# A change to a kernel

A Trainium2 kernel in raw Bass. Each change is traced through the code before it is run; then its result is given, and at the end why.

## The inputs

From the reference program:

~~~python
D_MODEL = 2048
BATCH = 1
SEQ = 256
DEPTH = 2
DEC_BATCH = 8
DEC_SEQ = 1
PAST_LEN = 2048
PAGE_SIZE = 128
N_A_LAYERS = DEPTH // 2
N_B_LAYERS = DEPTH - N_A_LAYERS
RMS_EPS = 1e-6
D_POOL = D_MODEL
POOL_WINDOWS = (2, 4, 8, 16)
N_POOL_GROUPS = len(POOL_WINDOWS)
POOL_GROUP_DIM = D_POOL // N_POOL_GROUPS
POOL_STATE = max(POOL_WINDOWS) - 1
HEAD_DIM = 128
DIL_PATTERNS = ((128, 1), (512, 4), (2048, 16))
N_DIL_GROUPS = len(DIL_PATTERNS)
HEADS_PER_GROUP = D_MODEL // 256
N_KV_HEADS = HEADS_PER_GROUP // 2
KV_DIM = N_KV_HEADS * HEAD_DIM
DIL_BLOCK = 128
MAX_WINDOW = max(w for w, _ in DIL_PATTERNS)
N_MEM = 256
MEM_HEADS = 4
MEM_HEAD_DIM = 128
MEM_DIM = MEM_HEADS * MEM_HEAD_DIM
D_FF = -(-8 * D_MODEL // (3 * 256)) * 256
kernel_name = 'yoco_pool_dilated_mem_decoder_step'
~~~

The reference program's inputs, by name, type and shape:

~~~text
x_prompt: float32 [1, 256, 2048]
x_sample: float32 [8, 1, 2048]
mem_prompt: float32 [1, 256, 2048]
state_pool: float32 [1, 8, 15, 2048]
cache_win_k: float32 [8, 2048, 4, 128]
cache_win_v: float32 [8, 2048, 4, 128]
cache_mem_k: float32 [2, 8, 256, 4, 128]
cache_mem_v: float32 [2, 8, 256, 4, 128]
norm_mix: float32 [2, 2048]
norm_mem_q: float32 [2, 2048]
norm_mem_kv: float32 [2, 2048]
norm_ffn: float32 [2, 2048]
pool_w_in: float32 [1, 2048, 2048]
pool_w_group: float32 [1, 4, 512, 512]
pool_scale: float32 [1, 2048]
pool_w_out: float32 [1, 2048, 2048]
norm_kv: float32 [2048]
w_k_shared: float32 [2048, 512]
w_v_shared: float32 [2048, 512]
dil_w_q: float32 [1, 2048, 3072]
dil_w_o: float32 [1, 1024, 2048]
mem_w_q: float32 [2, 2048, 512]
mem_w_k: float32 [2, 2048, 512]
mem_w_v: float32 [2, 2048, 512]
mem_w_o: float32 [2, 512, 2048]
ffn_w_gate: float32 [2, 2048, 5632]
ffn_w_up: float32 [2, 2048, 5632]
ffn_w_down: float32 [2, 5632, 2048]
norm_final: float32 [2048]
~~~

## The kernel

This version passes the check below. Parts that the changes do not touch are left out, as marked.

~~~python
from contextlib import ExitStack
import numpy as np
import concourse.bass as bass
from concourse import mybir
F32 = mybir.dt.float32
F32R = mybir.dt.float32r
ALU = mybir.AluOpType
ACT = mybir.ActivationFunctionType
AX = mybir.AxisListType
P = 128
D = 2048
DC = D // P
# ... lines 13 to 34 left out
PHASES = [
    ("memload0", 0, 2), ("memload1", 0, 1), ("xload", 0, 1), ("memload2", 0, 1),
    ("memv0", 4, 1), ("memk0", 4, 2), ("memv1", 4, 1), ("memk1", 4, 2),
# ... lines 38 to 46 left out
N0, G0 = {}, {}
# ... lines 48 to 58 left out
CACHED = [(("mem", 0), 7), (("mem", 1), 8), (("x", 0), 11), (("x", 1), 12), (("x", 2), 13), (("state", 0), 14)]
# ... lines 60 to 71 left out
GEN = {"memkv0": 0, "mix0": 1, "memq0": 2, "ffn0": 3, "kv": 4, "mix1": 5, "memq1": 6, "ffn1": 7}
# ... lines 73 to 78 left out
XHI = {"memkv0": 0, "mix0": 1}
# ... lines 80 to 82 left out
STAT = {"mem": 1, "mix0": 2, "memq0": 3, "ffn0": 4, "kv": 5, "memq1": 6, "ffn1": 7, "final": 8}
def trunk(nc, a, o):
    (y_p, y_s, pool_p, pool_s, wk_p, wv_p, k_s, v_s, mem_k_p, mem_v_p) = o
    ctx = ExitStack()
    with ctx:
        def sb(name, shape, dt=F32):
            return ctx.enter_context(nc.sbuf_tensor(name, shape, dt))
        def sem(name):
            return ctx.enter_context(nc.semaphore(name))
# ... lines 92 to 97 left out
        kx = sb("kx", [P, 2 * BLK])
# ... lines 99 to 123 left out
        memT = kx[:, :].rearrange("p (m t) -> p m t", m=DC)
# ... lines 125 to 161 left out
        S = tmp[:, 0:1152]
# ... lines 163 to 180 left out
        acc = ctx.enter_context(nc.psum_tensor("acc", [P, 4, 512], F32))
# ... lines 182 to 186 left out
        turned = sem("turned")
        acc_free = sem("acc_free")
# ... lines 189 to 195 left out
        xhi_ready, rows_summed, diag_ready = sem("xhi_ready"), sem("rows_summed"), sem("diag_ready")
        silu_ready = sem("silu_ready")
        zeros_ready = sem("zeros_ready")
# ... lines 199 to 264 left out
        def cached(key, j=0):
            s = CACHED_SLOT[key]
            if key[0] == "mem":
# ... lines 268 to 282 left out
        def load_cached(eng, key):
            kind, i = key
            done = cached_in[CACHED_SLOT[key]]
            if kind == "mem":
# ... lines 287 to 308 left out
        def landed(eng, n, half, more=0):
# ... lines 310 to 316 left out
        def output_item(k):
# ... lines 318 to 320 left out
            banks = ab if c == 1 else acc
# ... lines 322 to 326 left out
        def _(eng):
# ... lines 328 to 362 left out
            load_cached(eng, ("mem", 0))
            load_cached(eng, ("mem", 1))
# ... lines 365 to 392 left out
        def _(eng):
# ... lines 394 to 421 left out
            def side_copy(k, out):
                eng.wait_ge(side_turned, k + 1)
                rows, width = out.shape
                nc.scalar.copy(out, ab[0:rows, 0:2, :].rearrange("p b c -> p (b c)")[:, 0:width]).then_inc(side_free, 1)
            def copy_item(g, out, in_):
                eng.wait_ge(acc_free, g)
                nc.scalar.copy(out, in_).then_inc(acc_free, 1)
            def gain_column(gen, m):
                return GAIN["kv"][0] + m if gen == "kv" else GAIN[gen[:-1]][int(gen[-1])] + m
            def squares(gen, j, g):
                q = SQ0[gen]
                eng.wait_ge(acc_free, g + 1)
# ... lines 434 to 436 left out
            def high_tiles(gen, m0, g=None):
                if g is not None:
                    eng.wait_ge(acc_free, g + 1)
# ... lines 440 to 451 left out
            def memory_keys_turned(l, b):
                eng.wait_ge(kt_ready, KT0[f"m{l}"] + b + 1)
                src = ab[:, 0:2, :] if b < 4 else acc[:, 2 * (G0[f"mq{l}"] % 2):2 * (G0[f"mq{l}"] % 2) + 2, :]
                nc.scalar.copy(KTm(b).rearrange("p h j -> p (h j)"), src.rearrange("p b c -> p (b c)")).then_inc(kt_free, 1)
            def memory_queries(l):
# ... lines 457 to 460 left out
                root(STAT[f"memq{l}"])
# ... lines 462 to 464 left out
            def mem_attention(l):
# ... lines 466 to 471 left out
                def samples_exp(q):
                    softmax_exp([(PsM[:, q, :], acc[:, sc + q, 0:TP], 16 + q, 20 + q)])
# ... lines 474 to 479 left out
                    memory_keys_turned(l, b)
                head_exp(2)
                head_exp(3)
                upto(mo + 2)
                samples_exp(0)
                samples_exp(1)
            def ffn(l):
                for part in range(3):
                    n, g, turns = N0[f"f{l}g{part}"], G0[f"f{l}g{part}"], PARTS[part] // 2
                    def turn(i):
                        hi(n + 2, 4 * i)
                        if part == 0 and isinstance(i, int):
                            root(STAT[f"ffn{l}"])
                            nc.scalar.preload_act_table(ACT.Silu)
                        hi(n + 3, 4 * i)
                        eng.wait_ge(acc_free, 2 * i + (g + 1))
                        nc.scalar.activation(siluF, gateF, ACT.Silu).then_inc(silu_ready, 1)
                        hi(n + 4, 4 * i)
                        hi(n + 5, 4 * i)
                    upto(n + 1)
                    if part == 0:
                        turn(0)
                    with eng.Fori(1 if part == 0 else 0, turns) as i:
                        turn(i)
                    if part < 2:
                        nd = N0[f"f{l}d{part}"]
                        with eng.Fori(0, 4) as i:
                            for j in range(4):
                                hi(nd + 2 + j, 4 * i)
                        at[0] = nd + 18
                    else:
                        at[0] = n + 4 * turns + 2
            def rows_sum(key, c):
                cached_landed(eng, key)
                if c:
                    eng.wait_ge(rows_summed, c)
                nc.scalar.activation(ab[:, :, :].rearrange("p b c -> p (b c)"), cached(key), ACT.Square,
                                     accum_out=ssqc[:, c:c + 1]).then_inc(rows_summed, 1)
            def x_rows_sum(c, half):
                cached_landed(eng, ("x", c))
                eng.wait_ge(rows_summed, 2 + 2 * c + half)
                nc.scalar.activation(ab[:, 2:4, :].rearrange("p b c -> p (b c)"),
                                     cached(("x", c))[:, half * 1024:(half + 1) * 1024], ACT.Square,
                                     accum_out=ssqc[:, 2 + 2 * half + c:3 + 2 * half + c]).then_inc(rows_summed, 1)
            def high_x(gen, m, src, width):
                c = GAIN[gen[:-1]][0 if gen == "memkv0" else int(gen[-1])] + m
                return nc.scalar.activation(xs[:, m, 0, 0:width], src, ACT.Copy, scale=gains[:, c:c + 1]).then_inc(xhi_ready, 1)
            eng.dma_start(ident[:, :], a["c_ident"]).then_inc(ident_in, 16)
            for j, name in enumerate(("norm_mem_kv", "norm_mix", "norm_mem_q", "norm_ffn")):
                eng.dma_start(gain_rows[32 * j:32 * (j + 1), 0:P], a[name].rearrange("l (m p) -> (l m) p", p=P)).then_inc(gains_in, 16)
            for j, name in enumerate(("norm_kv", "norm_final")):
# ... lines 531 to 539 stand in the diff
            for m in range(DC):
                if m == 8:
                    eng.wait_ge(acc_free, G0["memload2"] + 1)
# ... lines 543 to 550 stand in the diff
            eng.wait_ge(rows_summed, 2)
            nc.scalar.activation(stdc[:, 0:2], ssqc[:, 0:2], ACT.Sqrt, bias=eps[:, :], scale=1.0 / D).then_inc(std_ready, 1)
            for m in range(DC):
                c = GAIN["memkv"][1] + m
                nc.scalar.activation((hA, hB)[m // 8][:, m % 8, 0, 0:TP], memT[:, m, :], ACT.Copy,
                                     scale=gains[:, c:c + 1]).then_inc(high_ready, 1)
            upto(N0["memk0"] + 1)
            eng.wait_ge(std_ready, STAT["mem"] + 1)
            for c in range(2):
                for half in range(2):
                    x_rows_sum(c, half)
                upto(N0["memk0"] + 2 + c)
            upto(N0["memv1"])
            eng.wait_ge(half_used, 2 * (N0["memk0"] + 4))
            for m in range(DC):
                high_x("mix0", m, x[:, m, :], T)
                if m % 4 == 3 and m < 12:
                    upto(N0["memv1"] + 1 + m // 4)
            upto(N0["win"] + 2)
            root(STAT["mix0"])
            upto(N0["grp"] + 1)
            for gi in range(4):
                upto(N0["grp"] + gi + 2)
                for j in range(2):
                    g = G0["grp"] + 2 * gi + j
                    eng.wait_ge(half_used, 2 * (N0["grp"] + gi) + 1 + j)
                    eng.wait_ge(acc_free, g)
                    for m in range(2):
                        c = GAIN["scale"][0] + 4 * gi + 2 * j + m
                        last = nc.scalar.activation(zF[:, 2 * gi + j, m, :], acc[:, 2 * (g % 2) + m, 0:T], ACT.Copy, scale=gains[:, c:c + 1])
                    last.then_inc(acc_free, 1)
            for j in range(8):
                upto(N0["wout"] + 2 * j + 3)
                high_tiles("memq0", 2 * j, G0["wout"] + j)
            memory_queries(0)
            mem_attention(0)
            high_items("ffn0", 0)
            ffn(0)
            for q in range(4):
                upto(N0["f0d2"] + 3 * q + 4)
                for j in range(2):
                    high_tiles("kv", 4 * q + 2 * j, G0["f0d2"] + 2 * q + j)
            upto(N0["ksh"] + 2)
            root(STAT["kv"])
            upto(N0["vsh"] + 3)
            side_copy(SIDE["kt"], stage)
            upto(N0["dq"])
            side_copy(SIDE["kt"] + 1, stage2[0:TS, 0:MEMD])
            for m in range(0, DC, 2):
                if m % 8 == 0:
                    eng.wait_ge(half_used, 2 * (N0["vsh"] + 3 + m // 8))
# ... lines 602 to 616 left out
            def dil_keys(b):
                if b in (0, 3):
                    eng.wait_ge(s_ready, NH_MEM + (NH - 2 if b == 0 else NH))
                for part in range(2):
                    g = gk + 2 * b + part
                    eng.wait_ge(turned, TURN0["dk"] + 2 * b + part + 1)
                    if part:
                        nc.scalar.copy(KTb(b)[:, :, P].rearrange("p (g k) -> p g k", g=NG),
                                       KT[:, :, TP + b].rearrange("p (o k) -> p o k", o=1).to_broadcast([P, NG, KVH]))
                    copy_item(g, KTb(b)[:, 6 * part:6 * part + 6, 0:P],
                              acc[:, 2 * (g % 2):2 * (g % 2) + 2, :].rearrange("p b (s c) -> p (b s) c", c=P)[:, 0:6, :])
# ... lines 628 to 652 left out
            root(STAT["final"], 0, 3)
            for k in range(1, 6, 2):
                eng.wait_ge(turned, TURN0["y"] + k + 1)
# ... lines 656 to 660 left out
        def _(eng):
# ... lines 662 to 666 left out
            def item_free(g, more=0):
                if g >= 2:
                    eng.wait_ge(acc_free, more + (g - 1))
            def products(out, s, col, tile, first, last):
                hi_, lo_ = tile
                w_hi, w_lo = whi[:, s, col:col + P], wlo[:, s, col:col + P]
                mm(out, w_hi, hi_, start=first, stop=False)
                mm(out, w_hi, lo_, start=False, stop=False)
                return mm(out, w_lo, hi_, start=False, stop=last)
            def xtile(k, width=T):
                return xs[:, k, 0, 0:width], xs[:, k, 1, 0:width]
            def htile(k, width=T):
                h, k = (hA, k) if k < 8 else (hB, k - 8)
                return h[:, k, 0, 0:width], h[:, k, 1, 0:width]
            def xs_wait(gen):
                return lambda k: eng.wait_ge(xs_ready, 16 * GEN[gen] + k + 1)
            def h_wait(base):
                return lambda k: eng.wait_ge(h_ready, base + k // 2 + 1) if k % 2 == 0 else None
            def pair_item(n, g, nb, tile, ready=None, nmore=0, gmore=0, width=T, after_first=None, halves=None):
                item_free(g, gmore)
                for i in range(nb):
                    for k in range(8):
                        if k % 4 == 0:
                            block_ready(n + i, k // 4, nmore)
                        if ready is not None:
                            ready(8 * i + k)
                        for m in range(2):
                            last = products(acc[:, 2 * (g % 2) + m, 0:width], (n + i) % NSPLIT, k * 256 + m * P,
                                            tile(8 * i + k, width), i == k == 0, i == nb - 1 and k == 7)
                        if k % 4 == 3:
                            last.then_inc(half_used, 1)
                            if halves is not None and 2 * i + k // 4 in halves:
                                halves[2 * i + k // 4]()
                    if i == 0 and after_first is not None:
                        after_first()
            def pair_phase(name, items, nb, tile, ready=None, width=T, after_first=None):
                for j in range(items):
                    pair_item(N0[name] + nb * j, G0[name] + j, nb, tile, ready if j == 0 else None, width=width,
                              after_first=after_first if j == 0 else None)
            def pair_loop(name, turns, items, tile, ready=None):
                with eng.Fori(0, turns) as i:
                    for j in range(items):
                        pair_item(N0[name] + 2 * j, G0[name] + j, 2, tile, ready if j == 0 else None,
                                  nmore=2 * items * i, gmore=items * i)
            def quad_item(n, g, nb, tile, ready, after_first=None):
                for i in range(nb):
                    block_ready(n + i, 1)
                    for m in range(4):
                        if i == 0 and m % 2 == 0:
                            item_free(g + m // 2)
                        for k in range(4):
                            if m == 0 and ready is not None:
                                ready(4 * i + k)
                            last = products(acc[:, 2 * ((g + m // 2) % 2) + m % 2, 0:T], (n + i) % NSPLIT,
# ... lines 721 to 727 stand in the diff
                    s = (n + i) % NSPLIT
                    for k in range(4):
                        if k % 2 == 0:
                            eng.wait_ge(hi_ready, 2 * (n + i) + k // 2 + 1)
                        if ready is not None:
                            ready(4 * i + k)
                        w_hi = whi[:, s, k * 512:(k + 1) * 512]
                        for c in range(2):
                            x_hi, x_lo = (part[:, c * P:(c + 1) * P] for part in (tile or xtile)(4 * i + k))
                            mm(acc[:, 2 * (g % 2) + c, :], x_hi, w_hi, start=i == k == 0, stop=False)
                            mm(acc[:, 2 * (g % 2) + c, :], x_lo, w_hi, start=False, stop=False)
                    for k in range(4):
                        if k % 2 == 0:
                            eng.wait_ge(lo_ready, 2 * (n + i) + k // 2 + 1)
                        w_lo = wlo[:, s, k * 512:(k + 1) * 512]
                        for c in range(2):
                            x_hi = (tile or xtile)(4 * i + k)[0][:, c * P:(c + 1) * P]
# ... lines 745 to 751 stand in the diff
                    eng.wait_ge(side_free, k)
                for rows, j, n, src in parts:
                    last = nc.tensor.transpose(ab[0:rows, j // 4, (j % 4) * P:(j % 4) * P + n],
                                               src, ident[0:src.shape[0], 0:src.shape[0]])
                last.then_inc(side_turned, 1)
            def turn_item(g, parts):
                item_free(g)
                for rows, j, n, src in parts:
                    last = nc.tensor.transpose(acc[0:rows, 2 * (g % 2) + j // 4, (j % 4) * P:(j % 4) * P + n],
                                               src, ident[0:src.shape[0], 0:src.shape[0]])
                last.then_inc(turned, 1)
            def row_statistics(k, d, samples):
                eng.wait_ge(diag_ready, d)
                for c in range(2):
                    last = mm(ab[:, 3, c * P:(c + 1) * P], ones[:, :], sq_flat[:, c * P:(c + 1) * P], start=True, stop=True)
                if samples:
                    last = mm(ab[:, 3, TP:T], ones[:, :], ssq[:, 0, 0:TS], start=True, stop=True)
                last.then_inc(stat_ready, 1)
            def statistics(k):
                eng.wait_ge(sq_added, 7 * (k - 2))
                for m in range(2):
                    last = mm(ab[:, 3, 0:T], ones[:, :], ssq[:, m, :], start=m == 0, stop=m == 1)
                last.then_inc(stat_ready, 1)
            def final_statistics(of, first):
                for c in range(3):
                    tn = P if c < 2 else TS
                    for m in range(2):
                        last = mm(ab[0:tn, 3, 300 + c:301 + c], of[:, m, c * P:c * P + tn], ones[:, 0:1],
                                  start=first and c == m == 0, stop=not first and m == 1, skip_group_check=True)
                return last
            def mem_attention(l):
                n, g = N0[f"mq{l}"], G0[f"mq{l}"]
                h0, k0 = H0[f"m{l}"], KT0[f"m{l}"]
                sc, vo = 2 * (g % 2), 2 * ((g + 1) % 2)
                def scores(h):
                    eng.wait_ge(acc_free, g + h // 2 + 1)
                    if h == 0:
                        eng.wait_ge(kt_free, k0 + 4)
                    if h >= 2:
                        eng.wait_ge(e_ready, E0[f"m{l}"] + h - 1)
                    for q in range(2):
                        last = mm(ab[:, h % 2, q * TP:(q + 1) * TP], qm[:, h, q * P:(q + 1) * P], mKT[:, l, h, :],
                                  start=True, stop=True)
                    last.then_inc(s_ready, 1)
                def turn_probabilities(h):
                    following(eng, p_ready)
                    for k in range(2):
                        for q in range(2):
                            last = nc.tensor.transpose(ab[:, 2, k * TP + q * P:k * TP + (q + 1) * P],
                                                       Pm[:, h % 2, q, k * P:(k + 1) * P], ident[:, :])
                    last.then_inc(t_ready, 1)
                def weigh(h):
# ... lines 804 to 806 left out
                    out = acc[:, vo + 1, 0:TP] if h % 2 else ab[:, 3, 0:TP]
# ... lines 808 to 810 left out
                def turn_keys(b):
                    key = (f"mk{l}", b // 2)
                    cached_landed(eng, key)
                    if b == 4:
                        eng.wait_ge(acc_free, g + 1)
# ... lines 816 to 818 left out
                    for h in range(NH_MEM):
                        for k in range(2):
                            j = 2 * h + k
                            dst = (ab[:, j // 4] if b < 4 else acc[:, sc + j // 4])[:, (j % 4) * P:(j % 4 + 1) * P]
                            last = nc.tensor.transpose(dst, rows[:, b % 2, k, h * P:(h + 1) * P], ident[:, :])
                    last.then_inc(kt_ready, 1)
                def sample_scores(q):
                    eng.wait_ge(qz_ready, l + 1)
                    eng.wait_ge(kt_free, k0 + TS)
                    for h in range(NH_MEM):
                        for b in range(4 * q, 4 * q + 4):
                            r = 32 * (b % 4)
                            last = mm(acc[r:r + NH_MEM, sc + q, 0:TP], QzM[:, b, h, :], KTm(b)[:, h, :],
# ... lines 832 to 839 left out
                def sample_values(q, between=None):
# ... lines 841 to 843 left out
                    for k in range(2):
                        for h in range(NH_MEM):
                            for b in range(4 * q, 4 * q + 4):
                                rows = cached((f"mv{l}", b // 2)).rearrange("p (b k c) -> p b k c", b=2, k=2)
                                r = 32 * (b % 4)
                                last = mm(acc[r:r + NH_MEM, vo + q, 0:P], PTzM[:, k, b, h, :],
# ... lines 850 to 857 left out
                pair_item(n, g, 2, xtile, xs_wait(f"memq{l}"), after_first=lambda: statistics(STAT[f"memq{l}"]),
# ... lines 859 to 880 left out
            def dil_scores(h):
                a_, hh, kv = (h // 2) % 2, h % 2, h // 2
                eng.wait_ge(acc_free, G0["dq"] + 3 * (h // 2) + 3)
# ... lines 884 to 911 left out
            def dil_sample_scores(q):
                eng.wait_ge(acc_free, gk + 8 * q + 8)
# ... lines 914 to 945 left out
            def dil_turn_outputs(q):
                following(eng, os_ready)
                nc.tensor.transpose(acc[:, q, 0:P], Os[:, q, :], ident[:, :]).then_inc(t_ready, 1)
            def dil_last():
                dil_scores(6)
                dil_turn_keys(0)
                dil_scores(7)
                dil_turn_keys(1)
                dil_turn_keys(2)
                dil_turn(6)
                dil_turn_keys(3)
                dil_out(6)
                dil_turn_keys(4)
                dil_turn(7)
                dil_sample_scores(0)
                dil_out(7)
                dil_turn_keys(5)
                dil_turn_keys(6)
                dil_turn_samples(0)
                dil_turn_keys(7)
                dil_sample_scores(1)
                dil_sample_values(0)
                dil_turn_samples(1)
                dil_turn_outputs(0)
                dil_sample_values(1)
                dil_turn_outputs(1)
            eng.wait_ge(ones_ready, 1)
            for i in range(12):
                mm(acc[:, 3, 0:P], ones[:, :], ones[:, :], start=True, stop=True)
            eng.wait_ge(ident_in, 16)
            eng.wait_ge(zeros_ready, 1)
            def turn_memory(g, c, j):
                cached_landed(eng, ("mem", c))
                turn_item(g, [(P, m, P, cached(("mem", c))[:, (8 * j + m) * P:(8 * j + m + 1) * P]) for m in range(8)])
            turn_memory(G0["memload0"], 0, 0)
            turn_memory(G0["memload0"] + 1, 0, 1)
            turn_memory(G0["memload1"], 1, 0)
            eng.wait_ge(gains_in, GAINS_IN)
            turn_item(G0["xload"], [(P, 0, P, gain_rows[:, 0:P]), (P, 1, 48, gain_rows[0:48, P:2 * P])])
            turn_memory(G0["memload2"], 1, 1)
            def turn_memory_keys(l):
                eng.wait_ge(acc_free, G0[f"memk{l}"] + 2)
                side_turn(SIDE["mk"] + l, [(P, 4 * c + h, P, mKT[:, l, h, c * P:(c + 1) * P])
                                           for c in range(2) for h in range(NH_MEM)])
            def turn_x(i):
                c, j = divmod(i, 2)
                cached_landed(eng, ("x", c))
                side_turn(SIDE["xt"] + i, [(P, m, P, cached(("x", c))[:, (8 * j + m) * P:(8 * j + m + 1) * P]) for m in range(8)])
            def turn_x_samples():
                cached_landed(eng, ("x", 2))
                side_turn(SIDE["xs"], [(P, m, 2 * TS, cached(("x", 2))[:, m * P:(m + 1) * P]) for m in range(8)])
            def turn_state(j):
# ... lines 998 to 1004 stand in the diff
                      halves={0: lambda: turn_x(3), 1: lambda: turn_state(0), 2: lambda: turn_state(1)})
            value_phase("memv1", htile, lambda k: eng.wait_ge(low_ready, k + 1), lambda: turn_memory_keys(0))
            pair_phase("memk1", 2, 2, htile, width=TP)
            pair_item(N0["win"], G0["win"], 2, xtile, xs_wait("mix0"),
                      after_first=lambda: row_statistics(STAT["mix0"], 2, True), halves={0: lambda: turn_memory_keys(1)})
            for j in range(1, 8):
                pair_item(N0["win"] + 2 * j, G0["win"] + j, 2, xtile)
            for gi in range(4):
                quad_item(N0["grp"] + gi, G0["grp"] + 2 * gi, 1, lambda k, gi=gi: htile(4 * gi + k), h_wait(2 * gi))
            def new_rows(j):
                return [(23, m, P, ut[:, 8 * j + m, :]) for m in range(8)]
            for j in range(8):
                pair_item(N0["wout"] + 2 * j, G0["wout"] + j, 2, htile, h_wait(H0["z"]) if j == 0 else None,
                          halves={0: lambda: side_turn(SIDE["ut"], new_rows(0)), 1: lambda: side_turn(SIDE["ut"] + 1, new_rows(1))}
                          if j == 0 else None)
            def ffn(l):
                for part in range(3):
                    g_, d_ = f"f{l}g{part}", f"f{l}d{part}"
                    turns = PARTS[part] // 2
                    if part == 0:
                        pair_item(N0[g_], G0[g_], 2, xtile, xs_wait(f"ffn{l}"), after_first=lambda: statistics(STAT[f"ffn{l}"]))
                        pair_item(N0[g_] + 2, G0[g_] + 1, 2, xtile)
                        with eng.Fori(1, turns) as i:
                            for j in range(2):
                                pair_item(N0[g_] + 2 * j, G0[g_] + j, 2, xtile, nmore=4 * i, gmore=2 * i)
                    else:
                        pair_loop(g_, turns, 2, xtile)
                    base = H0[f"f{l}"] + sum(PARTS[:part]) // 2
                    if part < 2:
                        pair_loop(d_, 4, 2, htile, h_wait(base))
                    else:
                        for q in range(4):
                            quad_item(N0[d_] + 3 * q, G0[d_] + 2 * q, 3, htile, h_wait(base) if q == 0 else None)
            def mem_layer(l):
                mem_attention(l)
                eng.wait_ge(h_ready, H0[f"m{l}"] + 5)
                for i in range(4):
                    quad_item(N0[f"mo{l}"] + i, G0[f"mo{l}"] + 2 * i, 1, htile, None)
                ffn(l)
            mem_layer(0)
            pair_phase("ksh", 2, 2, xtile, xs_wait("kv"), after_first=lambda: statistics(STAT["kv"]))
            def turn_shared(k, of, g):
                eng.wait_ge(acc_free, g + 2)
                side_turn(SIDE[k], [(P, 4 * c + h, P, of[:, h, c * P:(c + 1) * P]) for c in range(2) for h in range(KVH)])
            def turn_shared_samples(k, of):
                side_turn(SIDE[k] + 1, [(TS, h, P, of[:, h, TP:T]) for h in range(KVH)])
            keys = {0: lambda: turn_shared("kt", KT, G0["ksh"]), 1: lambda: turn_shared_samples("kt", KT)}
            values = {0: lambda: turn_shared("vt", VT, G0["vsh"]), 2: lambda: turn_shared_samples("vt", VT)}
            pair_item(N0["vsh"], G0["vsh"], 2, xtile)
            pair_item(N0["vsh"] + 2, G0["vsh"] + 1, 2, xtile, halves=keys)
            steps = [lambda h: dil_scores(h), lambda h: dil_scores(h + 1), lambda h: dil_turn(h), lambda h: dil_out(h),
                     lambda h: dil_turn(h + 1), lambda h: dil_out(h + 1)]
            for hp in range(4):
                for g in range(NG):
                    n, gi = N0["dq"] + 6 * hp + 2 * g, G0["dq"] + 3 * hp + g
                    first = (lambda hp=hp, g=g: steps[2 * g](2 * hp - 2)) if hp else None
                    pair_item(n, gi, 2, xtile, xs_wait("mix1") if hp == g == 0 else None, after_first=first,
# ... lines 1062 to 1068 left out
            for k in range(6):
# ... lines 1070 to 1079 left out
                elif k == 3:
                    eng.wait_ge(std_ready, STAT["final"] + 1)
# ... lines 1082 to 1085 left out
                for m in range(8):
                    last = nc.tensor.transpose((ab if c == 1 else acc)[0:rows, at + m // 4, (m % 4) * P:(m % 4 + 1) * P],
                                               xg[:, 8 * j + m, t0:t0 + rows], ident[:, :])
                last.then_inc(turned, 1)
        @block.vector
        def _(eng):
# ... lines 1092 to 1105 left out
            def banks(g, width=T):
                return acc[:, 2 * (g % 2):2 * (g % 2) + 2, 0:width]
            def columns(g):
                return acc[:, 2 * (g % 2):2 * (g % 2) + 2, :].rearrange("p b (s c) -> p (b s) c", c=P)
            def twice(ap):
                return ap.rearrange("p (o t) -> p o t", o=1).to_broadcast([P, 2, ap.shape[1]])
            def rms(k, width=T, cols=0, signal=None):
                eng.wait_ge(std_ready, k + 1)
                if width:
                    v.reciprocal(R[:, 0:width], std[:, 0:width])
                if cols:
                    v.reciprocal(Rc[:, 0:2], stdc[:, 0:2])
                if cols == 3:
                    last = v.reciprocal(Rc[0:TS, 2:3], stdc[0:TS, 2:3])
                    if signal is not None:
                        last.then_inc(signal, 1)
                eng.drain()
            def split_x(gain, m0, width=T):
                def dst(m, part):
                    return xs[:, m, part, 0:width]
                for m in (m0, m0 + 1):
                    v.tensor_scalar(dst(m, 0), x[:, m, 0:width], gains[:, gain + m:gain + m + 1], None, ALU.mult)
                eng.drain()
                for m in (m0, m0 + 1):
                    v.scalar_tensor_tensor(out=dst(m, 1), in0=x[:, m, 0:width], scalar=gains[:, gain + m:gain + m + 1],
                                           in1=dst(m, 0).bitcast(F32), op0=ALU.mult, op1=ALU.subtract).then_inc(xs_ready, 1)
            def low_tiles(gen, m0):
                for m in (m0, m0 + 1):
                    c = GAIN["kv"][0] + m if gen == "kv" else GAIN[gen[:-1]][int(gen[-1])] + m
                    eng.wait_ge(xs_high, XS0[gen] + m + 1)
                    v.scalar_tensor_tensor(out=xs[:, m, 1, :], in0=x[:, m, :], scalar=gains[:, c:c + 1],
                                           in1=xs[:, m, 0, :].bitcast(F32), op0=ALU.mult, op1=ALU.subtract).then_inc(xs_ready, 1)
            def add_x(g, m0):
                dst = x[:, m0:m0 + 2, :]
                v.tensor_tensor(dst, banks(g), dst, ALU.add).then_inc(acc_free, 1)
            def final_tiles(m0):
                eng.drain()
                for m in (m0, m0 + 1):
                    c = GAIN["final"][0] + m
                    last = v.tensor_scalar(xg[:, m, :], x[:, m, :], gains[:, c:c + 1], None, ALU.mult)
                last.then_inc(y_ready, 1)
            def split_h(h, t, src, tn=2):
                v.tensor_copy(h[:, t, 0, :], src)
                eng.drain()
                v.tensor_tensor(h[:, t, 1, :], src, h[:, t, 0, :].bitcast(F32), ALU.subtract).then_inc(h_ready, 1)
            side = ab[:, 0:2, :].rearrange("p b c -> p (b c)")
            side_columns = ab[:, 0:2, :].rearrange("p b (s c) -> p (b s) c", c=P)
            v.memset(ones[:, :], 1.0).then_inc(ones_ready, 1)
            v.memset(eps[:, :], EPS)
            v.memset(ab[:, :, :], 0.0).then_inc(zeros_ready, 1)
            def memory_turned(g, c, j):
# ... lines 1157 to 1167 stand in the diff
                eng.wait_ge(xhi_ready, 16 * XHI[gen] + m + 1)
                v.scalar_tensor_tensor(out=xs[:, m, 1, 0:width], in0=src, scalar=gains[:, c:c + 1],
                                       in1=xs[:, m, 0, 0:width].bitcast(F32), op0=ALU.mult, op1=ALU.subtract).then_inc(xs_ready, 1)
            def low_memory(m):
                h, k, c = (hA, hB)[m // 8], m % 8, GAIN["memkv"][1] + m
                eng.wait_ge(high_ready, m + 1)
                v.scalar_tensor_tensor(out=h[:, k, 1, 0:TP], in0=memT[:, m, :], scalar=gains[:, c:c + 1],
                                       in1=h[:, k, 0, 0:TP].bitcast(F32), op0=ALU.mult, op1=ALU.subtract).then_inc(low_ready, 1)
            def diagonals(c0):
                eng.wait_ge(rows_summed, 6 if c0 else 2)
                if c0:
                    v.tensor_tensor(ssqc[:, 2:4], ssqc[:, 2:4], ssqc[:, 4:6], ALU.add)
                    eng.drain()
                for c in range(2):
                    last = v.tensor_scalar(sq_flat[:, c * P:(c + 1) * P], ident[:, :], ssqc[:, c0 + c:c0 + c + 1], None, ALU.mult)
                return last
            def memory_keys(l, j):
                block_used(N0[f"memk{l}"] + 2 * j + 1)
                g = G0[f"memk{l}"] + j
                v.tensor_tensor(mKT[:, l, 2 * j:2 * j + 2, :], banks(g, TP), twice(R[:, 0:TP]), ALU.mult).then_inc(acc_free, 1)
            def memory_values(l):
                g = G0[f"memv{l}"]
                block_used(N0[f"memv{l}"] + 3)
                for c in range(2):
                    last = v.tensor_scalar(mV[:, l, c, :], acc[:, 2 * (g % 2) + c, :], Rc[:, c:c + 1], None, ALU.mult)
                last.then_inc(acc_free, 1)
            def memory_keys_staged(l):
                eng.wait_ge(side_turned, SIDE["mk"] + l + 1)
                v.tensor_copy((stage_u, stage2)[l], side).then_inc(side_free, 1)
            def x_turned(i):
                c, j = divmod(i, 2)
                eng.wait_ge(side_turned, SIDE["xt"] + i + 1)
                v.tensor_copy(x[:, 8 * j:8 * j + 8, c * P:(c + 1) * P], side_columns).then_inc(side_free, 1)
            def x_samples_turned():
                eng.wait_ge(side_turned, SIDE["xs"] + 1)
                v.tensor_copy(x[:, :, TP:T].rearrange("p (h m) b -> p m b h", h=2),
                              side_columns[:, :, 0:2 * TS].rearrange("p m (b h) -> p m b h", h=2)).then_inc(side_free, 1)
            def state_turned(j):
                eng.wait_ge(side_turned, SIDE["st"] + j + 1)
                for q in range(2):
                    w = 2 << (2 * j + q)
                    rows = side_columns[:, 4 * q:4 * q + 4, 0:TS * NST].rearrange("p s (b t) -> p s b t", t=NST)
                    last = v.tensor_reduce(wsum[:, 8 * j + 4 * q:8 * j + 4 * q + 4, :], rows[:, :, :, NST - (w - 1):NST],
                                           AX.X, ALU.add)
                last.then_inc(side_free, 1)
# ... lines 1213 to 1222 stand in the diff
            upto(N0["memk0"])
            memory_values(0)
            x_samples_turned()
            upto(N0["memk0"] + 1)
            x_turned(0)
            x_turned(1)
            upto(N0["memk0"] + 2)
            x_turned(2)
            memory_keys(0, 0)
            x_turned(3)
            upto(N0["memk0"] + 3)
            state_turned(0)
            state_turned(1)
            eng.wait_ge(stat_ready, STAT["mem"])
            diagonals(2)
            squares = sq_flat[:, TP:TP + P].rearrange("p (m b) -> p m b", b=TS)
            v.tensor_tensor(squares, x[:, :, TP:T], x[:, :, TP:T], ALU.mult)
            eng.drain()
            v.tensor_reduce(ssq[:, 0, 0:TS], squares.rearrange("p m b -> p b m"), AX.X, ALU.add).then_inc(diag_ready, 1)
            for m in range(6, 12):
                low_memory(m)
            upto(N0["memv1"])
            memory_keys(0, 1)
            for m in range(12, DC):
                low_memory(m)
            for m in range(DC):
                low_x("mix0", m, x[:, m, :], T)
                if m in (3, 7, 11):
                    upto(N0["memv1"] + 1 + m // 4)
                if m == 3:
                    memory_keys_staged(0)
            upto(N0["memk1"])
            memory_values(1)
            upto(N0["memk1"] + 2)
            memory_keys(1, 0)
            upto(N0["memk1"] + 3)
            v.memset(tmp[:, 0:6 * UP], 0.0)
            upto(N0["win"])
            memory_keys(1, 1)
            upto(N0["win"] + 1)
            memory_keys_staged(1)
            eng.drain()
            for j in range(8):
                n, g = N0["win"] + 2 * j, G0["win"] + j
                upto(n + 2)
                if j == 0:
                    eng.wait_ge(mask_in, 32)
                    rms(STAT["mix0"])
                if j == 4:
                    eng.wait_ge(stored[1], STORED[1])
                upto(n + 3)
# ... lines 1274 to 1278 left out
                v.tensor_tensor(usm, b[:, :, TP:T], twice(R[:, TP:T]), ALU.mult).then_inc(acc_free, 1)
# ... lines 1280 to 1299 left out
            for gi in range(4):
                upto(N0["grp"] + gi + 2)
                for j in range(2):
                    block_used(N0["grp"] + gi)
                    eng.wait_ge(acc_free, G0["grp"] + 2 * gi + j + 1)
# ... lines 1305 to 1342 left out
            def mem_attention(l):
# ... lines 1344 to 1346 left out
                def queries(j):
                    block_used(n + 2 * j + 1)
                    v.tensor_tensor(qm[:, 2 * j:2 * j + 2, :], banks(g + j), twice(R[:, :]), ALU.mult).then_inc(acc_free, 1)
# ... lines 1350 to 1361 left out
                def head_finish(h):
                    following(eng, o_ready)
                    head_out(h, acc[:, 2 * ((g + 1) % 2) + 1, 0:TP] if h % 2 else ab[:, 3, 0:TP])
                def samples_max(q):
                    eng.wait_ge(scored, SC0[f"m{l}"] + 4 * q + 4)
                    maxima([(acc[:, 2 * (g % 2) + q, 0:TP], 16 + q, AX.X)])
# ... lines 1368 to 1377 left out
                def samples_rows(q):
                    eng.wait_ge(v_used, VU0[f"m{l}"] + 4 * q + 4)
                    v.tensor_copy(Os[:, q, :], acc[:, 2 * ((g + 1) % 2) + q, 0:P]).then_inc(os_ready, 1)
# ... lines 1381 to 1383 left out
                rms(STAT[f"memq{l}"])
# ... lines 1385 to 1435 left out
            def ffn(l, gen):
                for part in range(3):
                    n, g, turns = N0[f"f{l}g{part}"], G0[f"f{l}g{part}"], PARTS[part] // 2
                    e0 = 22 * l + sum(PARTS[:part]) // 2
                    def turn(i, h, t):
                        first = part == 0 and isinstance(i, int)
                        lo(n + 2, 4 * i)
                        if first:
                            rms(STAT[f"ffn{l}"])
                        lo(n + 3, 4 * i)
                        block_used(n + 1, 4 * i)
                        v.tensor_tensor(gateF, banks(g), twice(R[:, :]), ALU.mult).then_inc(acc_free, 1)
# ... lines 1448 to 1453 left out
                        v.tensor_tensor(upF, banks(g + 1), siluF, ALU.mult).then_inc(acc_free, 1)
# ... lines 1455 to 1466 left out
                    if part < 2:
                        nd, gd = N0[f"f{l}d{part}"], G0[f"f{l}d{part}"]
                        with eng.Fori(0, 4) as i:
                            for j in range(2):
# ... lines 1471 to 1474 left out
                                v.tensor_tensor(dst, banks(gd + j), dst, ALU.add).then_inc(acc_free, 1)
# ... lines 1476 to 1494 left out
            for j in range(2):
                upto(n + 2 * j + 2)
                if j == 0:
                    rms(STAT["kv"])
                upto(n + 2 * j + 3)
                block_used(n + 2 * j + 1)
                v.tensor_tensor(KT[:, 2 * j:2 * j + 2, :], banks(G0["ksh"] + j), twice(R[:, :]), ALU.mult).then_inc(acc_free, 1)
            v.memset(Vrep, 0.0)
            for j in range(2):
# ... lines 1504 to 1511 left out
                v.tensor_tensor(VT[:, 2 * j:2 * j + 2, :], banks(G0["vsh"] + j), twice(R[:, :]), ALU.mult).then_inc(acc_free, 1)
# ... lines 1513 to 1552 left out
            for hp in range(4):
                for j in range(6):
                    n, g = N0["dq"] + 6 * hp + j, G0["dq"] + 3 * hp + j // 2
                    upto(n + 2)
                    if j % 2:
                        block_used(n)
                        dst = qd[:, hp % 2, j // 2]
                        v.tensor_tensor(dst, banks(g), twice(R[:, :]), ALU.mult).then_inc(acc_free, 1)
# ... lines 1561 to 1604 left out
            samples_out(acc[:, 0, 0:P], NH, 0)
            dil_samples_rows(1)
            following(eng, t_ready)
            samples_out(acc[:, 1, 0:P], NH, 1).then_inc(h_ready, 1)
# ... lines 1609 to 1619 left out
            rms(STAT["final"], 0, 3, rms_ready)
            for k in range(0, 6, 2):
                eng.wait_ge(turned, TURN0["y"] + k + 1)
# ... lines 1623 to 1625 left out
        def _(eng):
# ... lines 1627 to 1633 left out
            def taken(g):
                eng.wait_ge(acc_free, g + 1)
# ... lines 1636 to 1735 left out
~~~

## The check

Each version is built for the chip and then run in the instruction-level simulator with its race detector on. The run must end, and the outputs must be finite and agree with the reference within bounds. A version can fail by a data race, a semaphore race, a deadlock, NaN or inf, wrong values, a read of memory that it has not written, or a refusal by the build. The simulator fills memory that was never written with NaN and refuses most reads of bytes that still belong to an earlier tile. The race detector takes semaphore waits and drains, with what follows from them, as order. Queue order serves between TensorE's matmuls and transposes, except in the row-tile case below; on another engine it does not order a compute instruction's write after an earlier compute instruction's read, whatever the distance. It also counts as data races, when nothing orders them, two engines on one PSUM bank and 32-partition quadrant, reads included; two matmuls from different row tiles of one tiling mode into one bank and quadrant; and two Pool instructions in which different Q7 cores both read or both write the same 16 partitions, the cores being counted from each operand's start partition. A wait on an engine's compute instruction covers its earlier compute instructions. Most reads of SBUF or PSUM bytes last written under another tensor's name are refused, padding included.

## Change 1, to the kernel above

~~~diff
--- before.py
+++ after.py
@@ -531,9 +531,12 @@
                 eng.dma_start(gain_rows[16 * j:16 * (j + 1), P:2 * P], a[name].rearrange("(m p) -> m p", p=P)).then_inc(gains_in, 16)
             eng.dma_start(gain_rows[32:48, P:2 * P], a["pool_scale"].rearrange("l (m p) -> (l m) p", p=P)).then_inc(gains_in, 16)
             nc.scalar.preload_act_table(ACT.Copy)
-            eng.wait_ge(zeros_ready, 1)
-            for c in range(2):
-                rows_sum(("mem", c), c)
+            def memory_turned(g, c, j):
+                eng.wait_ge(turned, g + 1)
+                eng.wait_ge(acc_free, g)
+                src = acc[:, 2 * (g % 2):2 * (g % 2) + 2, :].rearrange("p b (s c) -> p (b s) c", c=P)
+                nc.scalar.copy(memT[:, 8 * j:8 * j + 8, c * P:(c + 1) * P], src).then_inc(acc_free, 1)
+            memory_turned(G0["memload0"] + 1, 0, 1)
             at[0] = 1
             hi_half(0, 0)
             eng.wait_ge(acc_free, G0["xload"] + 1)
@@ -543,8 +546,12 @@
                 high_x("memkv0", m, memT[:, m, :], TP)
                 if m == 1:
                     hi_half(0, 1)
+                    memory_turned(G0["memload2"], 1, 1)
                 if m % 4 == 3 and m < 12:
                     upto(1 + m // 4)
+            eng.wait_ge(zeros_ready, 1)
+            for c in range(2):
+                rows_sum(("mem", c), c)
             eng.dma_start(mask[:, :, :], a["c_mask"]).then_inc(mask_in, 16)
             eng.dma_start(invc, a["c_inv"]).then_inc(mask_in, 16)
             root(STAT["mem"], TP)
@@ -721,7 +728,7 @@
                                             k * 512 + m * P, tile(4 * i + k), i == k == 0, i == nb - 1 and k == 3)
                         if m % 2 == 1:
                             last.then_inc(half_used, 1)
-            def value_phase(name, tile, ready, after):
+            def value_phase(name, tile, ready, after, behind=0):
                 n, g = N0[name], G0[name]
                 item_free(g)
                 for i in range(4):
@@ -745,7 +752,7 @@
                             last = mm(acc[:, 2 * (g % 2) + c, :], x_hi, w_lo, start=False, stop=i == 3 and k == 3)
                         if k % 2 == 1:
                             last.then_inc(half_used, 1)
-                    if i == 0:
+                    if i == behind:
                         after()
             def side_turn(k, parts):
                 if k:
@@ -998,7 +1005,8 @@
                 cached_landed(eng, ("state", 0))
                 side_turn(SIDE["st"] + j, [(P, m, TS * NST, cached(("state", 0), j)[0:TS * NST, m * P:(m + 1) * P])
                                            for m in range(8)])
-            value_phase("memv0", None, xs_wait("memkv0"), lambda: row_statistics(STAT["mem"], 1, False))
+            value_phase("memv0", None, xs_wait("memkv0"), lambda: row_statistics(STAT["mem"], 1, False),
+                        behind=3)
             pair_item(N0["memk0"], G0["memk0"], 2, xtile, width=TP,
                       halves={0: lambda: turn_x_samples(), 1: lambda: turn_x(0), 2: lambda: turn_x(1), 3: lambda: turn_x(2)})
             pair_item(N0["memk0"] + 2, G0["memk0"] + 1, 2, xtile, width=TP,
@@ -1157,11 +1165,11 @@
                 eng.wait_ge(turned, g + 1)
                 v.tensor_copy(memT[:, 8 * j:8 * j + 8, c * P:(c + 1) * P], columns(g)).then_inc(acc_free, 1)
             memory_turned(G0["memload0"], 0, 0)
-            memory_turned(G0["memload0"] + 1, 0, 1)
+            eng.wait_ge(acc_free, G0["memload1"])
             memory_turned(G0["memload1"], 1, 0)
             eng.wait_ge(turned, TURN0["xload"] + 1)
             v.tensor_copy(gains[:, :], acc[:, 2 * (G0["xload"] % 2), 0:176]).then_inc(acc_free, 1)
-            memory_turned(G0["memload2"], 1, 1)
+            eng.wait_ge(acc_free, G0["memload2"] + 1)
             eng.drain()
             def low_x(gen, m, src, width):
                 c = GAIN[gen[:-1]][0 if gen == "memkv0" else int(gen[-1])] + m
@@ -1213,10 +1221,9 @@
             eng.wait_ge(ident_in, 16)
             for m in range(DC):
                 low_x("memkv0", m, memT[:, m, :], TP)
-                if m == 1:
-                    diagonals(0).then_inc(diag_ready, 1)
                 if m % 4 == 3:
                     upto(m // 4)
+            diagonals(0).then_inc(diag_ready, 1)
             rms(STAT["mem"], TP, 2)
             for m in range(6):
                 low_memory(m)
~~~

### Trace

1. The diff, hunk by hunk.
 - Scalar, before the loop: `rows_sum` for both mem chunks and the `zeros_ready` wait leave. A scalar `memory_turned` enters, called for item `G0["memload0"] + 1`. It touches `acc`, `memT`, `turned`, `acc_free`.
 - Scalar loop: `memory_turned(G0["memload2"], 1, 1)` follows `hi_half(0, 1)` at m == 1. The `zeros_ready` wait and both `rows_sum` calls now follow the loop (`ab`, `ssqc`, `rows_summed`).
 - Tensor `value_phase`: new parameter `behind`, default 0, and the test `i == behind`.
 - Tensor call for memv0: `behind=3`, so `row_statistics` follows the fourth block (`ab` bank 3, `diag_ready`, `stat_ready`).
 - Vector: two `memory_turned` calls become waits on `acc_free`.
 - Vector: `diagonals(0)` moves behind the `low_x` loop (`sq_flat`, `diag_ready`).

2. Item numbers. From `PHASES`: memload0 has items 0 and 1, memload1 has 2, xload 3, memload2 4, memv0 5, memk0 6 and 7. Item g uses `acc` banks 2*(g%2) and the next one. Freeing item g raises `acc_free` to g+1.

3. Can two increments of `acc_free` meet out of order now that two engines free items?
 - Vector frees item 0, giving 1.
 - Scalar waits `turned` >= 2 and `acc_free` >= 1, copies item 1, giving 2.
 - Vector waits `eng.wait_ge(acc_free, G0["memload1"])`, which is 2, and frees item 2, giving 3.
 - Vector frees xload, giving 4.
 - Scalar waits `acc_free` >= 4 and `turned` >= 5, frees item 4, giving 5.
 - Vector waits 5, and its next free is `memory_values(0)`, giving 6.
 Each hand-over between engines has a wait on the previous value, so every value has one meaning.

4. PSUM banks. Scalar reads item 1 in banks 2 and 3. Tensor meanwhile may write item 2 in banks 0 and 1, after `item_free(2)` asks `acc_free` >= 1. Item 3 reuses banks 2 and 3 after `acc_free` >= 2, which is the scalar copy's own increment. Item 4 takes banks 0 and 1 after 3. Scalar then reads banks 0 and 1 while memv0 (item 5) writes banks 2 and 3 after 4, the xload read. Item 6 takes banks 0 and 1 after 5. The Trainium skill's PSUM page says any two engines on one bank and quadrant collide, reads included; here no two are there together.

5. Is the scalar copy legal and of the right shape? `src` is two banks as [128, 8, 128], fp32. The destination `memT[:, 8:16, 0:128]`, then `memT[:, 8:16, 128:256]`, is [128, 8, 128] inside `kx`, fp32 too. Scalar may read PSUM and write SBUF.

6. Who writes `memT` before each read? Rows 0 to 7 come from items 0 and 2, both vector; scalar reads m = 0..7 after `eng.wait_ge(acc_free, G0["xload"] + 1)`, that is 4, which also covers `gains`. Rows 8 to 15 come from items 1 and 4, written by scalar itself. This same-engine read after write needs a wait or an explicit drain; at m == 8 the line `eng.wait_ge(acc_free, G0["memload2"] + 1)` asks 5, which only scalar's own last copy gives. Vector reads rows 8 to 15 after its new wait for 5, and the `eng.drain()` after it covers vector's own copies and gains.

7. Does the new placement stall anyone? At m == 1 scalar waits for `turned` 5. Tensor reaches item 4 after item 3, which needs `acc_free` 2 and `gains_in`; both come from instructions scalar issued before its loop. Item 4 needs `acc_free` 3, from vector item 2, which needs only 2. The value 4 comes from vector's xload copy. None of these needs `high_x` or a later scalar instruction. Vector waiting for 5 holds `low_x`, but scalar's copy of item 4 does not need `low_x`. No cycle.

8. The statistics chain. Old: tensor after block 0 waits `diag_ready`. New: tensor must run blocks 0 to 3 first. Block 0 with k = 0..3 needs `xs_ready` 1..4; the last block needs 13..16. Those come from scalar `high_x` and vector `low_x`, with weight halves from `upto(1)`, `upto(2)`, `upto(3)` on scalar at m = 3, 7, 11 and `upto(0)` to `upto(3)` on vector at m = 3 to 15. The body of `upto` is left out; these calls have not moved. After its loop scalar runs `rows_sum`, `rows_summed` reaches 2, vector runs `diagonals(0)` and `diag_ready` becomes 1. Tensor runs `row_statistics` and `stat_ready` becomes 1, then scalar's `root` and vector's `rms` proceed. On scalar `rows_sum` stands before `root`, and on vector `diagonals` before `rms`, so no engine waits on something behind itself.

9. Is `ab` touched by someone else while the late `rows_sum` writes all four banks? Vector's memset is ordered by `zeros_ready`, which moved with it. Tensor's first use of `ab` is `row_statistics`, behind `diag_ready` >= 1, behind `rows_summed` >= 2. The side turns of memk0 follow in tensor queue order. The second `rows_sum` waits `rows_summed` >= 1 before overwriting the first's output. `eps` is written before the memset that signals `zeros_ready`, and `root` still follows that wait.

10. Do the raw mem rows still stand when `rows_sum` reads them later? The places of `cached(("mem", c))` and the waits of the loads that reuse them are left out. Of printed writes, those now ahead of `rows_sum` include those to `gains`, `xs`, `memT` and the split halves. The printed writes to the `hA`/`hB` tiles, `mV`, `mKT`, `x` and the staged buffers come after `root` or `rms`, hence after both sums. A reuse guarded only through an early scalar signal would be exposed, but no printed line shows one.

11. `sq_flat`: `diagonals(0)` writes it, tensor reads it after `diag_ready`, and `diagonals(2)` still waits `stat_ready` >= 1. The memv1 call keeps `behind=0`, so `turn_memory_keys(0)` stays put. `ssqc` is read by the Sqrt after `eng.wait_ge(rows_summed, 2)`, unchanged.

12. Weighing. Values, banks and semaphore counts agree through the hand-over, and the late statistics stay in an acyclic chain. The riskiest new access is scalar's read of its own `memT` rows 8 to 15, closed by the `acc_free` >= 5 wait at m == 8. What remains is the unseen reuse of the mem slots. The forecast is a pass.

Verdict before the run: it passes the check (chance of passing: 77 in 100).

### Result

The version passed the check. It also gave the right result on a Trainium2 chip.

## Why change 1 passed

A near version failed with a data race:

~~~text
RaceCondition: Single-core race (core 0)
READ(kx) without proper synchronization with prior op WRITE(kx) which is Activation instruction #14, but this READ is only synchronized with Activation instructions through #9.
Prior Instruction I-1304 : ACT TensorCopy wait:S[acc_free]>=4 out=[dt.float32@kx_set+2176:[[4096, 128], [256, 8], [1, 128]]] in=[dt.float32@acc_set:[[2048, 128], [1, 1024]]]  update:S[acc_free]++1
Current Instruction I-1319 : ACT Activation out=[dt.float32r@xs_set+4224:[[8448, 128], [1, 256]]] in=[dt.float32@kx_set+2048:[[4096, 128], [1, 256]], 0, dt.float32@gains_set+8:[[176, 128], [1, 1]], 0] func=ActivationFunctionType.Copy  update:S[xhi_ready]++1
~~~

From that version to this one:

~~~diff
--- before.py
+++ after.py
@@ -542,4 +542,6 @@
             eng.wait_ge(acc_free, G0["xload"] + 1)
             for m in range(DC):
+                if m == 8:
+                    eng.wait_ge(acc_free, G0["memload2"] + 1)
                 high_x("memkv0", m, memT[:, m, :], TP)
                 if m == 1:
~~~

Moving two `memory_turned` copies to the scalar engine makes that engine both write and read `memT` rows 8 to 15. The second copy is issued at m == 1, and `high_x` reads row 8 at m == 8. Queue order does not complete that write first. The Trainium skill's VectorE page says a same-engine read after write needs a semaphore and reports stale reads, one of them of a ScalarE accumulator output; the message applies the rule to this ScalarE pair.

What orders the pair is `if m == 8: eng.wait_ge(acc_free, G0["memload2"] + 1)`, that is `acc_free` >= 5. Only the copy's own `.then_inc(acc_free, 1)` supplies the fifth increment.

The near version lacks exactly those two lines. Its message names the pair. I-1304 waits `acc_free>=4` and writes `kx_set+2176`, which is 8 * 256 + 128, the start of `memT[:, 8:16, 128:256]`. I-1319 reads `kx_set+2048`, 256 wide, which is `memT[:, 8, :]`. The write is Activation instruction #14, and the read is ordered only through #9. That #9 is covered by the wait for 4, which follows the item 1 copy, is likely.

In the kernel before the change the same wait ordered the vector engine's copy before the scalar read.

The trace in hindsight. Step 6 decided it: it asked for a wait on scalar's own `memT` write and found the `acc_free` >= 5 wait at m == 8; step 12 ranked that access as the riskiest. The recount agrees: items 0 to 4 raise `acc_free` to 1 to 5, and the message shows the copy waiting for 4, as step 3 says. Step 8 rested on the left-out body of `upto`, and step 10 on the left-out places of `cached` and on the loads that reuse them. The pass settles both doubts for the checker: no deadlock arose and no reuse of the mem rows raced with the later `rows_sum`. The correct result on a chip agrees with that.

To carry over. When a copy moves onto the engine that later reads its output, check that a wait that covers that copy, such as one on its own increment, or an explicit drain stands before the first such read, and do not treat a wait once meant for another engine as redundant.
